# A change to a kernel

A Trainium2 kernel in raw Bass. Each change is traced through the code before it is run; then its result is given, and at the end why.

## The inputs

From the reference program:

~~~python
D_MODEL = 2048
BATCH = 1
SEQ = 256
DEPTH = 2
HEAD_DIM = 128
D_MIX = D_MODEL
N_HEADS_A = 10
N_HEADS_B = 6
N_HEADS_C = 8
N_HEADS_D = 8
IDX_HEADS = 16
IDX_DIM = 64
TOPK_MAX = 256
DILATED = ((128, 1), (512, 4), (2048, 16))
BLOCK = 128
ROPE_THETA = 10000.0
EPS = 1e-6
A_Q = N_HEADS_A * HEAD_DIM
IDX_Q = IDX_HEADS * IDX_DIM
B_W = N_HEADS_B * HEAD_DIM
C_W = N_HEADS_C * HEAD_DIM
D_W = N_HEADS_D * HEAD_DIM
SPLIT0 = (A_Q, HEAD_DIM, HEAD_DIM, IDX_Q, IDX_DIM, IDX_HEADS, B_W, B_W, B_W, D_MIX)
SPLIT1 = (C_W, C_W, C_W, D_W, D_W, D_W, N_HEADS_D, D_MIX)
IN0 = sum(SPLIT0)
IN1 = sum(SPLIT1)
F32 = jnp.float32
DEPTH_2 = 1
GDN_HEADS = 8
GDN_HEAD_DIM = 128
GDN_WIDTH = GDN_HEADS * GDN_HEAD_DIM
GDN_CONV = 4
GDN_CHUNK = 64
RWKV_HEAD_DIM = 64
RWKV_HEADS = 16
RWKV_WIDTH = RWKV_HEADS * RWKV_HEAD_DIM
RWKV_DECAY_LORA = 96
RWKV_ICLR_LORA = 96
RWKV_SHIFT_COLS = 3 * RWKV_WIDTH + RWKV_DECAY_LORA + RWKV_ICLR_LORA
RWKV_LN_EPS = 64e-5
S5_GROUP = 16
S5_WIDTH = 1024
def setup_inputs(seed=0):
    out = dict(first_inputs(seed))
    for name, value in second_inputs(seed + 1).items():
        if name != "x":
            out[name + "_2"] = value
    return out
def setup_inputs(seed=0):
    import zlib
    import numpy as np
    out = dict(_drawn_inputs(seed))
    spreads = {}
    factors = {}
    for name, (base, spread) in spreads.items():
        noise = np.random.default_rng([zlib.crc32(name.encode()), seed]).standard_normal(out[name].shape)
        drawn = base * np.exp(spread * noise) if base else spread * noise
        out[name] = __import__('jax').numpy.asarray(drawn.astype(out[name].dtype))
    for name, factor in factors.items():
        out[name] = (out[name] * factor).astype(out[name].dtype)
    return out
~~~

## The kernel

This version passes the check below. Parts that the changes do not touch are left out, as marked.

~~~python
from contextlib import ExitStack
import numpy as np
import concourse.bass as bass
from concourse import mybir
F32 = mybir.dt.float32
F32R = mybir.dt.float32r
ALU = mybir.AluOpType
ACT = mybir.ActivationFunctionType
AX_X = mybir.AxisListType.X
P = 128
SEQ = 256
MT = SEQ // P
D = 2048
EPS = 1e-6
NEG = -1.0e30
class Phase:
# ... lines 17 to 22 left out
    def sb(self, name, shape, dt=F32):
        return self.stack.enter_context(self.nc.sbuf_tensor(f"{self.name}_{name}", shape, dt))
    def ps(self, name, shape):
        bank = self.stack.enter_context(self.nc.psum_tensor(f"{self.name}_{name}", [P, 512], F32))
# ... lines 27 to 29 left out
    def sem(self, name):
        s = self.nc.alloc_semaphore(f"{self.name}_{name}")
        self.sems.append(s)
        return s
# ... lines 34 to 41 left out
        self.eng, self.sem, self.last = eng, sem, 0
# ... lines 43 to 51 left out
TN, KC = 512, 2
# ... lines 53 to 55 left out
        self.Wv, self.c0, self.w, self.KT, self.outv, self.aT = Wv, c0, w, KT, outv, aT
        self.rows = self.rows_in = self.squares = self.act_takes = self.dve_takes = self.scale = self.dest = None
class Stream:
# ... lines 59 to 69 left out
        self.stored = [ph.sem(f"stored{s}") for s in range(2)]
# ... lines 71 to 77 left out
    def add(self, W, out, cols=None, width=TN):
# ... lines 79 to 83 left out
        for c0 in range(lo, hi, width):
# ... lines 85 to 100 left out
    def _hi(self, act):
# ... lines 102 to 106 left out
        self.nc.scalar.copy(self.hi[:, c % RING, :, 0:t.w], self.raw[:, c % RAW, :, 0:t.w]).then_inc(self.hi_done, 1)
        self.n_hi += 1
    def _lo(self, dve):
# ... lines 110 to 112 left out
        self.nc.vector.tensor_tensor(self.lo[:, c % RING, :, 0:t.w], self.raw[:, c % RAW, :, 0:t.w],
                                     self.hi[:, c % RING, :, 0:t.w].bitcast(F32), ALU.subtract).then_inc(self.lo_done, 1)
# ... lines 115 to 121 left out
        for _ in range(n):
# ... lines 123 to 126 left out
    def sp_out(self, sp):
        while t := self.ended("sp"):
            s = t.n % 2
            if t.outv is not None:
                sp.wait_ge(self.staged[s], t.n // 2 + 1)
                src = self.stage[:, s, :, 0:t.w] if t.rows is None else t.rows[:, :, t.c0:t.c0 + t.w]
                sp.dma_start(t.outv[:, :, t.c0:t.c0 + t.w], src).then_inc(self.stored[s], 16)
    def act(self, act, n):
        for _ in range(n):
            self.act_out(act)
            self.at["act"] += 1
            while self.n_hi < min(len(self.chunks), self.at["act"] + AHEAD):
                self._hi(act)
    def act_out(self, act):
        while t := self.ended("act"):
# ... lines 142 to 144 left out
            elif t.rows is None:
                act.wait_ge(self.used, t.end)
                if t.dest is None and t.stores > 1:
                    act.wait_ge(self.stored[s], 16 * (t.stores - 1))
                act.wait_ge(self.scales, t.scale + 1)
                dest = self.stage[:, s, :, 0:t.w] if t.dest is None else t.dest
                for m in range(MT):
                    last = self.nc.scalar.activation(dest[:, m, :], self.acc[s][m][:, 0:t.w], ACT.Copy,
                                                     scale=self.row_scale[:, t.scale, m:m + 1])
# ... lines 154 to 157 left out
    def dve(self, dve, n):
        for _ in range(n):
            self.dve_out(dve)
            self.at["dve"] += 1
            while self.n_lo < min(len(self.chunks), self.at["dve"] + AHEAD):
                self._lo(dve)
    def dve_out(self, dve):
        while t := self.ended("dve"):
            if t.dve_takes:
                t.dve_takes(t)
            elif t.rows is not None:
                dve.wait_ge(self.used, t.end)
                dve.wait_ge(*t.rows_in)
                for m in range(MT):
                    r = t.rows[:, m, t.c0:t.c0 + t.w]
                    last = self.nc.vector.tensor_tensor(r, self.acc[t.n % 2][m][:, 0:t.w], r, ALU.add)
                last.then_inc(self.staged[t.n % 2], 1)
    def pe(self, pe, n):
        nc = self.nc
        for _ in range(n):
            c = self.at["pe"]
            t, k0 = self.chunks[c]
            s = t.n % 2
            if k0 == 0 and t.n >= 2:
                pe.wait_ge(self.staged[s], t.n // 2)
            pe.wait_ge(self.lo_done, c + 1)
            for k in range(k0, k0 + KC):
                for m in range(MT):
                    for a, b, first, end in ((0, self.hi, True, False), (0, self.lo, False, False), (1, self.hi, False, True)):
                        last = nc.tensor.matmul(self.acc[s][m][:, 0:t.w], t.aT[a][:, k, m * P:(m + 1) * P],
                                                b[:, c % RING, k - k0, 0:t.w],
                                                start=(k == 0 and first), stop=(k == t.KT - 1 and end))
            last.then_inc(self.used, 1)
            self.at["pe"] += 1
    def wait_stored(self, eng, tiles):
        for s in range(2):
            n = max((t.stores for t in tiles if t.n % 2 == s and t.outv is not None), default=0)
            if n:
                eng.wait_ge(self.stored[s], 16 * n)
# ... lines 197 to 201 left out
class Pace:
    def __init__(self, mm, n, points):
        self.mm, self.n, self.points = mm, n, points
        self.i = {"act": 0, "dve": 0, "pe": 0}
    def due(self, who):
        i = self.i[who]
        self.i[who] += 1
        return (i + 1) * self.n // self.points - i * self.n // self.points
    def pe(self, pe, points=1):
        self.mm.pe(pe, sum(self.due("pe") for _ in range(points)))
    def act(self, act, points=1):
        self.mm.act(act, sum(self.due("act") for _ in range(points)))
    def dve(self, dve, points=1):
        self.mm.dve(dve, sum(self.due("dve") for _ in range(points)))
class Steps:
    def __init__(self, eng, sem):
        self.eng, self.own, self.count = eng, sem, {}
    def link(self, ins):
        self.tell(ins, self.own)
    def tell(self, ins, sem, wait=True):
        n = self.count.get(id(sem), 0) + 1
        self.count[id(sem)] = n
        ins.then_inc(sem, 1)
        if wait:
            self.eng.wait_ge(sem, n)
class Turner:
    def __init__(self, nc, ph, ident, name="turn", banks=None):
        self.nc, self.ident = nc, ident
        self.bank = [b.rearrange("p (a b) -> p a b", a=4) for b in banks] if banks else [ph.ps(f"{name}{b}", [P, 4, P]) for b in range(2)]
        self.turned = ph.sem(f"{name}_turned")
        self.copied = ph.sem(f"{name}_copied")
# ... lines 233 to 239 stand in the diff
                pe.wait_ge(self.copied, self.n_pe - 1)
            for j, s in enumerate(srcs):
                rows, cols = s.shape[0], s.free_size()
                last = self.nc.tensor.transpose(self.bank[self.n_pe % 2][0:cols, j, 0:rows], s,
                                                self.ident[0:rows, 0:rows])
# ... lines 245 to 255 stand in the diff
            self.n_copy += 1
    def copy_hi(self, act, jobs, base=0):
        for j, (srcs, (hi, lo), ready) in enumerate(jobs, base):
            act.wait_ge(self.turned, j + 1)
            self.nc.scalar.copy(hi, self.bank[j % 2]).then_inc(self.hi_copied, 1)
    def copy_lo(self, dve, jobs, base=0):
        for j, (srcs, (hi, lo), ready) in enumerate(jobs, base):
            dve.wait_ge(self.hi_copied, j + 1)
            self.nc.vector.tensor_tensor(lo, self.bank[j % 2], hi.bitcast(F32), ALU.subtract).then_inc(self.copied, 1)
    def all_copied(self, eng, n):
        eng.wait_ge(self.copied, n)
class SoftmaxHeads:
    def __init__(self, nc, ph, ident, units):
        self.nc, self.ident, self.units = nc, ident, units
        self.lg_ps = [ph.ps(f"lg_ps{b}", [P, SEQ]) for b in range(2)]
        self.turner = Turner(nc, ph, ident)
# ... lines 272 to 279 left out
        (self.lg_full, self.lg_masked, self.lg_max, self.p_exp, self.p_counted, self.pT_full, self.pT_copied,
         self.o_full, self.o_recip, self.o_done) = (ph.sem(s) for s in (
             "lg_full", "lg_masked", "lg_max", "p_exp", "p_counted", "pT_full", "pT_copied", "o_full",
             "o_recip", "o_done"))
        self.counted = [sum(1 for x in units[:i + 1] if x.get("count") is not None) for i in range(len(units))]
    def p_ready(self, eng, u):
        if self.units[u].get("count") is not None:
            eng.wait_ge(self.p_counted, self.counted[u])
        else:
            eng.wait_ge(self.p_exp, u + 1)
    def tensor(self, pe, pace):
        nc, U = self.nc, self.units
        for u in range(len(U) + 3):
            if u < len(U):
                x = U[u]
                if x.get("ready"):
                    pe.wait_ge(*x["ready"])
# ... lines 297 to 323 left out
    def scalar(self, act, pace):
        nc, U = self.nc, self.units
        for u in range(len(U) + 3):
            if u < len(U):
# ... lines 328 to 333 left out
                nc.scalar.activation(self.p[:, u % 3, 0:ns], self.lg[:, u % 2, 0:ns], ACT.Exp,
                                     bias=self.nmx[:, u % 4:u % 4 + 1],
                                     accum_out=self.sm[:, u % 4:u % 4 + 1]).then_inc(self.p_exp, 1)
            v = u - 2
            if 0 <= v < len(U):
# ... lines 339 to 342 left out
                nc.scalar.copy(self.pT[:, v % 2, 0:n, :], self.pT_ps[:, 0:n, :]).then_inc(self.pT_copied, 1)
            pace.act(act)
    def vector(self, dve, pace):
        nc, U = self.nc, self.units
        for u in range(len(U) + 3):
            if u < len(U):
# ... lines 349 to 353 left out
                nc.vector.scalar_tensor_tensor(self.lg[:, u % 2, 0:ns], self.lg_ps[u % 2][:, 0:ns], x["scale"],
                                               x["mask"], x.get("op", ALU.mult), ALU.add).then_inc(self.lg_masked, 1)
# ... lines 356 to 376 left out
def seam(nc, name, C, mm, x, projected, behind, mixed=None, norms=(), rows_out=None, clear=None, early=None):
    NB, NN = D // TN, len(norms)
    with Phase(nc, name) as ph:
# ... lines 380 to 386 left out
        ident = ph.sb("ident", [P, P])
        gate_in, const_in, gw_in, silu, gated, res_in, squares, root, own, first_norm, normed, rows_done, rows_stored, cleared = (
            ph.sem(s) for s in ("gate_in", "const_in", "gw_in", "silu", "gated", "res_in", "squares", "root", "own", "first_norm",
                                "normed", "rows_done", "rows_stored", "cleared"))
        x_in = [ph.sem(f"x_in{g}") for g in range(NB)]
        turner = Turner(nc, ph, ident)
        factor = mm.n_scales
# ... lines 394 to 411 left out
        with nc.Block() as block:
# ... lines 413 to 447 left out
            def _(pe):
                def turn(j):
                    turner.turn(pe, plan[j])
# ... lines 451 to 608 left out
HD = 128
N_A, N_B, N_I, DI = 10, 6, 16, 64
TOPK = min(256, SEQ // 4)
EVEN_MIX = (N_A + 2) * HD + N_I * DI + DI + N_I + 3 * N_B * HD
C_KA = N_A * HD
C_VA = C_KA + HD
C_IQ = C_VA + HD
C_IK = C_IQ + N_I * DI
C_IW = C_IK + DI
C_QB = C_IW + N_I
# ... lines 619 to 621 left out
def even_mix(nc, name, C, mm, needed, values, behind, proj, y):
    SC = float(HD) ** -0.5
    with Phase(nc, name) as ph:
        pr = ph.sb("pr", [P, MT, EVEN_MIX])
# ... lines 626 to 632 left out
        ident = ph.sb("ident", [P, P])
        W = 2 * N_B * HD
# ... lines 635 to 639 left out
        qkT = ph.sb("qkT", [P, N_A + 1 + 2 * N_B, SEQ])
# ... lines 641 to 647 left out
        v_in, const_in, roped, dots_full, dots_relu, added, chosen, own_v, stored = (ph.sem(s) for s in (
            "v_in", "const_in", "roped", "dots_full", "dots_relu", "added", "chosen", "own_v", "stored"))
        prv = proj.rearrange("(m p) n -> p m n", p=P)
        def heads(m, c0, n, w=HD):
            return [pr[:, m, c0 + i * w:c0 + (i + 1) * w] for i in range(n)]
        jobs = []
        for m in range(MT):
            cols = slice(m * P, (m + 1) * P)
            srcs = heads(m, 0, N_A + 1) + heads(m, C_QB, 2 * N_B)
# ... lines 657 to 659 left out
            srcs = heads(m, C_IQ, N_I // 2) + [ikk[:, m, :]]
# ... lines 661 to 663 left out
        units = []
        for m in range(MT):
            ns = (m + 1) * P
            cols = slice(m * P, (m + 1) * P)
            for h in range(N_B):
                units.append(dict(q=qkT[:, N_A + 1 + h, cols], k=qkT[:, N_A + 1 + N_B + h, 0:ns], ns=ns, scale=SC,
                                  mask=band[:, m, 0:ns], count=count[:, m, 0:ns],
                                  v=[pr[:, j, C_VB + h * HD:C_VB + (h + 1) * HD] for j in range(m + 1)],
                                  out=pr[:, m, C_QB + h * HD:C_QB + (h + 1) * HD]))
        for m in range(MT):
            ns = (m + 1) * P
            cols = slice(m * P, (m + 1) * P)
            for h in range(N_A):
                units.append(dict(q=qkT[:, h, cols], k=qkT[:, N_A, 0:ns], ns=ns, scale=SC,
                                  mask=sel[:, m, 0:ns],
# ... lines 679 to 681 left out
        turner = soft.turner
        dots = [(m, h) for m in range(MT) for h in range(N_I)]
        n_all = ticks(behind)
        n_load, n_rope, n_dots, n_top, n_end = 6, n_all // 2, n_all // 8, n_all // 10, n_all // 10
# ... lines 686 to 688 left out
        soft_pace = Pace(mm, n_all - n_rope - n_dots - n_top - n_end, len(units) + 3)
        with nc.Block() as block:
# ... lines 691 to 699 left out
            def _(pool):
                mm.wait_stored(pool, needed)
                for m in range(MT):
                    pool.dma_start(pr[:, m, 0:C_VB], prv[:, m, 0:C_VB]).then_inc(x_in[m], 16)
                mm.wait_stored(pool, values)
                pool.dma_start(pr[:, :, C_VB:EVEN_MIX], prv[:, :, C_VB:EVEN_MIX]).then_inc(v_in, 16)
                yv = y.rearrange("(m p) n -> p m n", p=P)
                pool.wait_ge(soft.o_done, MT * N_B)
                pool.dma_start(yv[:, :, N_A * HD:D], pr[:, :, C_QB:C_QB + N_B * HD]).then_inc(stored, 16)
                done = MT * N_B
                for m, h0, h1 in ((0, 0, N_A), (1, 0, N_A // 2), (1, N_A // 2, N_A)):
                    done += h1 - h0
                    pool.wait_ge(soft.o_done, done)
                    pool.dma_start(yv[:, m, h0 * HD:h1 * HD], pr[:, m, h0 * HD:h1 * HD]).then_inc(stored, 16)
                pool.wait_ge(stored, 64)
            @block.tensor
            def _(pe):
# ... lines 717 to 731 left out
                pe.wait_ge(v_in, 16)
# ... lines 733 to 735 left out
            def _(act):
                mm.act_out(act)
                mm.act(act, n_rope)
                turner.copy(act, jobs)
                for n, (m, h) in enumerate(dots):
# ... lines 741 to 744 left out
                    nc.scalar.activation(relu[:, n % 4, 0:ns], soft.lg_ps[n % 2][:, 0:ns], ACT.Relu,
                                         scale=float(DI) ** -0.5).then_inc(dots_relu, 1)
                    dots_pace.act(act)
                mm.act(act, n_top)
                soft.scalar(act, soft_pace)
                mm.act(act, n_end)
            @block.vector
            def _(dve):
                st = Steps(dve, own_v)
# ... lines 754 to 756 left out
                for m in range(MT):
                    dve.wait_ge(x_in[m], 16)
                    for c0, n, w, co, si in ((0, N_A + 1, HD, cos, sin), (C_QB, 2 * N_B, HD, cos, sin),
                                             (C_IQ, N_I + 1, DI, cosi, sini)):
                        hw = w // 2
                        x = pr[:, m, c0:c0 + n * w].rearrange("p (h d) -> p h d", h=n)
                        a, b = x[:, :, 0:hw], x[:, :, hw:w]
                        cb = co[:, m, :].unsqueeze(1).broadcast_to([P, n, hw])
                        sb_ = si[:, m, :].unsqueeze(1).broadcast_to([P, n, hw])
# ... lines 766 to 771 left out
                        V.tensor_tensor(a, tv[0], tv[1], ALU.subtract)
                        st.link(V.tensor_tensor(b, tv[2], tv[3], ALU.add))
                        rope_pace.dve(dve)
                    V.tensor_scalar(iw[:, m, :], pr[:, m, C_IW:C_IW + N_I], float(N_I) ** -0.5, None, ALU.mult)
                    st.tell(V.tensor_copy(ikk[:, m, :].rearrange("p (a d) -> p a d", a=2),
                                          pr[:, m, C_IK:C_IK + DI].unsqueeze(1).broadcast_to([P, 2, DI])), roped)
                for n, (m, h) in enumerate(dots):
# ... lines 779 to 791 left out
                    for _ in range(TOPK // 8):
                        st.link(V.max(top8[:, :], s))
                        st.link(V.match_replace(s, top8[:, :], s, TAKEN))
                        top_pace.dve(dve)
                    st.link(V.tensor_scalar(s, s, TAKEN / 2, None, ALU.is_lt))
                    st.link(V.tensor_scalar(s, s, -NEG, NEG, ALU.mult, ALU.add))
                    st.link(V.tensor_tensor(sel[:, m, 0:ns], s, causal[:, m, 0:ns], ALU.add))
                dve.sem_inc(chosen, 1)
                soft.vector(dve, soft_pace)
                mm.dve(dve, n_end)
N_C, N_D = 8, 8
C_QC, C_KC, C_VC = 0, N_C * HD, 2 * N_C * HD
C_QD, C_KD, C_VD = 3 * N_C * HD, 3 * N_C * HD + N_D * HD, 3 * N_C * HD + 2 * N_D * HD
C_FL = 3 * (N_C + N_D) * HD
ODD_MIX = C_FL + N_D
# ... lines 807 to 813 stand in the diff
        causal = ph.sb("causal", [P, MT, SEQ])
        before = ph.sb("before", [P, P])
        upto = ph.sb("upto", [P, P])
        after = ph.sb("after", [P, P])
        ones = ph.sb("ones", [P, P])
        pick = ph.sb("pick", [N_D, N_D, P])
        ident = ph.sb("ident", [P, P])
        bf = ph.sb("bf", [P, N_D])
        lf = ph.sb("lf", [P, MT, N_D])
        e1 = ph.sb("e1", [P, MT, N_D])
# ... lines 824 to 842 stand in the diff
            for h in range(N_D):
                units.append(dict(q=qkT[:, 2 * N_C + h, m * P:(m + 1) * P], k=qkT[:, 2 * N_C + N_D + h, 0:ns],
                                  ns=ns, scale=cum[:, m, h:h + 1], op=ALU.add, mask=causal[:, m, 0:ns],
                                  extra=(pick[:, h, :], ncT[:, 0:ns]),
                                  v=[pr[:, j, C_VD + h * HD:C_VD + (h + 1) * HD] for j in range(m + 1)],
                                  out=pr[:, m, C_QD + h * HD:C_QD + (h + 1) * HD]))
        soft = SoftmaxHeads(nc, ph, ident, units)
# ... lines 850 to 858 stand in the diff
                mm.sp_out(sp)
                sp.dma_start(bf[:, :], bcast_rows(b_f)).then_inc(const_in, 16)
                sp.dma_start(causal[:, :, :], C["causal"].rearrange("(m p) n -> p m n", p=P)).then_inc(const_in, 16)
                for t, c in ((before, "before"), (upto, "upto"), (after, "after"), (ones, "ones"), (ident, "ident")):
                    sp.dma_start(t[:, :], C[c]).then_inc(const_in, 16)
                sp.dma_start(pick[:, :, :], C["pick"].rearrange("a (b c) -> a b c", b=N_D)).then_inc(const_in, 16)
                mm.sp(sp, n_all)
# ... lines 866 to 878 stand in the diff
                    done += h1 - h0
                    pool.wait_ge(soft.o_done, done)
                    pool.dma_start(yv[:, m, (N_C + h0) * HD:(N_C + h1) * HD],
                                   pr[:, m, C_QD + h0 * HD:C_QD + h1 * HD]).then_inc(stored, 16)
                pool.wait_ge(stored, 64)
            @block.tensor
# ... lines 885 to 936 stand in the diff
                mm.pe(pe, n_end)
            @block.scalar
            def _(act):
# ... lines 940 to 972 stand in the diff
            @block.vector
            def _(dve):
# ... lines 975 to 1026 stand in the diff
G_H, G_W = 8, 1024
R_H, R_D, R_W, R_LORA = 16, 64, 1024, 96
R_FEAT = 3 * R_W + 2 * R_LORA
S_W, S_G, S_C, S_N = 1024, 64, 16, 64
O_GZ = 3 * G_W
O_GB = O_GZ + G_W
O_GA = O_GB + G_H
O_RF = O_GA + G_H
O_RZ = O_RF + R_FEAT
O_SU = O_RZ + R_W
O_SZ = O_SU + S_W
O_GL = O_SZ + S_W
N_IN = O_GL + 3 * D
QUAD = 4
LEVELS = (2, 4, 8, 16, 32, 64)
class Inverter:
    def __init__(self, nc, ph, joins, banks):
# ... lines 1044 to 1046 left out
        self.x_full, self.x_done, self.y_full, self.y_done, self.t_full, self.t_done = (ph.sem(s) for s in (
            "inv_x_full", "inv_x_done", "inv_y_full", "inv_y_done", "inv_t_full", "inv_t_done"))
    def tensor(self, pe, rnd, lT, m, mT, ident, pace):
        nc, L, HW = self.nc, len(LEVELS), P // 2
        for l, b in enumerate(LEVELS):
# ... lines 1052 to 1079 left out
    def vector(self, dve, rnd, m, pace):
        V, L, HW = self.nc.vector, len(LEVELS), P // 2
        for l, b in enumerate(LEVELS):
            for i in range(2):
                dve.wait_ge(self.x_full, (rnd * L + l) * 2 + i + 1)
                j = self.joins[:, l, :].unsqueeze(1).broadcast_to([P, QUAD, HW])
# ... lines 1086 to 1088 left out
            for i in range(2):
                dve.wait_ge(self.y_full, (rnd * L + l) * 2 + i + 1)
                even = m[i].rearrange("p (n two b) -> p n two b", two=2, b=b)[:, :, 0, :]
                V.tensor_tensor(even, even, self.yb[i][:, 0:QUAD * HW].rearrange("p (n b) -> p n b", b=b),
                                ALU.subtract).then_inc(self.y_done, 1)
            pace.dve(dve)
    def scalar(self, act, rnd, mT, pace):
        for l in range(len(LEVELS)):
            pace.act(act)
            pace.act(act)
            for i in range(2):
                act.wait_ge(self.t_full, (rnd * len(LEVELS) + l) * 2 + i + 1)
                self.nc.scalar.copy(mT[i], self.tb[i]).then_inc(self.t_done, 1)
    def finished(self, eng, rnd):
        eng.wait_ge(self.t_done, 2 * len(LEVELS) * (rnd + 1))
def heads4(ap):
    return ap.rearrange("p (h s) -> p h s", h=QUAD)
def gdn(nc, name, C, mm, needed, behind, proj, conv_w, a_log, dt_bias, norm_w, out):
    H, CH = G_H, MT
    NQ = H // QUAD
    with Phase(nc, name) as ph:
# ... lines 1110 to 1128 left out
        ident = ph.sb("ident", [P, P])
        upto = ph.sb("upto", [P, P])
        ones = ph.sb("ones", [P, P])
# ... lines 1132 to 1147 left out
        S = ph.sb("S", [P, Q4])
# ... lines 1149 to 1156 left out
        s = {n: ph.sem(n) for n in names}
        part_in = [s["q_in"], s["k_in"], s["v_in"]]
        bank = [ph.ps(f"bank{i}", [P, 512]) for i in range(4)]
        turner = Turner(nc, ph, ident, banks=bank[2:4])
# ... lines 1161 to 1163 left out
        n_all = ticks(behind)
        pace = Pace(mm, n_all, 6 + NU + 3 + 4 * MT + NQ * (4 * MT + 2 * len(LEVELS)) + 6)
        jobs = []
# ... lines 1167 to 1172 left out
        with nc.Block() as block:
# ... lines 1174 to 1200 left out
            def _(act):
# ... lines 1202 to 1212 left out
                for u in range(NU + 3):
                    if u < NU:
# ... lines 1215 to 1217 left out
                        for c in range(2):
                            A(cv[:, u % 4, c, :], bank[u % IN_BANKS][:, c * SEQ:(c + 1) * SEQ], ACT.Copy,
                              scale=cw[:, 3, 2 * u + c:2 * u + c + 1]).then_inc(s["first_tap"], 1)
# ... lines 1221 to 1223 left out
                    if u >= 3:
                        v = u - 3
                        act.wait_ge(s["back_full"], v + 1)
                        p, c0 = v * 2 * P // G_W, v * 2 * P % G_W
# ... lines 1228 to 1263 left out
            def _(pe):
# ... lines 1265 to 1307 left out
                for q in range(NQ):
# ... lines 1309 to 1342 left out
                    for m in range(MT):
# ... lines 1344 to 1358 left out
                        ob = bank[3 - m]
# ... lines 1360 to 1375 left out
            def _(dve):
                V = nc.vector
                st = Steps(dve, s["own_v"])
                W = G_W
# ... lines 1380 to 1474 left out
                        st.tell(V.tensor_tensor(lm, heads4(bank[1]), lo, ALU.mult), s["l_done"])
# ... lines 1476 to 1524 left out
def rwkv_prepare(nc, name, C, mm, needed, behind, padded, mu, w0, w_up, a0, a_up, k_k, k_a, r_k, al, be, ka, rh, vv, bonus, carry):
    NF = R_FEAT
    W = R_W
    HB = [(0, 512), (512, 1024)]
    with Phase(nc, name) as ph:
# ... lines 1530 to 1534 left out
        ident = ph.sb("ident", [P, P])
# ... lines 1536 to 1555 left out
        bank = [ph.ps(f"bank{i}", [P, 512]) for i in range(4)]
        turner = Turner(nc, ph, ident, banks=bank[0:2])
        jobs = [([ft[:, m, 3 * W:3 * W + R_LORA], ft[:, m, 3 * W + R_LORA:NF]], lT[:, m, :, :], (s["tanh"], m + 1))
                for m in range(MT)]
        PR, before = (padded[i:i + SEQ, O_RF:O_RF + NF] for i in (1, 0))
        n_all = ticks(behind)
        pace = Pace(mm, n_all, 28)
        with nc.Block() as block:
# ... lines 1564 to 1637 left out
            def _(pe):
                T = nc.tensor
                def turn(m):
                    if m:
                        pe.wait_ge(s["c_read"], m)
                    turner.turn(pe, jobs[m:m + 1])
# ... lines 1644 to 1680 left out
                st = Steps(dve, s["own_v"])
# ... lines 1682 to 1746 left out
def rwkv(nc, name, C, mm, needed, behind, proj, al, be, ka, rh, vv, bonus, carry, lnx_w, lnx_b, out, early):
    W, CH = R_W, MT
# ... lines 1749 to 1751 left out
    with Phase(nc, name) as ph:
        tok = {n: ph.sb(n, [P, MT, W]) for n in ("be", "ka", "vv")}
        src = ph.sb("src", [P, 2, W])
# ... lines 1755 to 1758 left out
        ident = ph.sb("ident", [P, P])
# ... lines 1760 to 1779 left out
        bank = [ph.ps(f"bank{i}", [P, 512]) for i in range(4)]
        turner = Turner(nc, ph, ident, banks=bank[2:4])
        inv = Inverter(nc, ph, joins, bank)
        jobs = []
# ... lines 1784 to 1789 left out
        n_all = ticks(behind)
# ... lines 1791 to 1925 left out
                st = Steps(dve, s["own_v"])
# ... lines 1927 to 2012 left out
JJ = S_W // P
PC = 2 * S_C
GROUP = NJ // 4
def s5_tables(nc, name, C, mm, behind, a_re, a_im, log_dt, b_re, b_im, c_re, c_im, out):
    levels = [1, 2, 4, 8, 16, 32, 64, 128]
    with Phase(nc, name) as ph:
# ... lines 2019 to 2037 left out
        CT = ph.sb("CT", [P, 3, JJ, P])
        parity = ph.sb("parity", [P, 4])
        ident = ph.sb("ident", [P, P])
# ... lines 2041 to 2046 left out
        stored = [ph.sem(f"stored{i}") for i in range(2)]
        turner = Turner(nc, ph, ident)
        jobs_p = [([prm[:, i, :] for i in g], par[:, g[0]:g[-1] + 1, :], (s["prm_ready"], 1)) for g in ((0, 1, 2, 3), (4,))]
        jobs_c = [([cp[:, k, g + i, :] for i in range(4)], CT[:, k, g:g + 4, :], (s["bc_ready"], 1)) for k in range(3) for g in range(0, JJ, 4)]
# ... lines 2051 to 2053 left out
        n_all = ticks(behind)
# ... lines 2055 to 2116 left out
                st = Steps(dve, s["own_v"])
# ... lines 2118 to 2199 left out
        self.ph, self.tiles, self.tables, self.d, self.C = ph, tiles, tables, d, C
# ... lines 2201 to 2203 left out
        self.ident = ph.sb("ident", [P, P])
        self.u = ph.sb("u", [P, MT, S_W])
        self.dd = ph.sb("dd", [P, S_W])
        self.const_in, self.skip_in = ph.sem("const_in"), ph.sem("skip_in")
# ... lines 2208 to 2217 left out
def s5_scan(nc, C, mm, rows, behind, out):
    SLOTS, TG = 3, 4
    ph, mag, BT, CT, ident, u, dd = rows.ph, rows.mag, rows.BT, rows.CT, rows.ident, rows.u, rows.dd
# ... lines 2221 to 2229 left out
    s = {n: ph.sem(n) for n in ("scaled", "step", "bu_full", "q_done", "y_step", "y_out",
                                "y_act", "stored")}
# ... lines 2232 to 2234 left out
    turner = Turner(nc, ph, ident, banks=yb)
    jobs = [([u[:, m, (g + i) * P:(g + i + 1) * P] for i in range(4)], uT[:, g:g + 4, m * P:(m + 1) * P], mm.taken(rows.tiles[g // 4]))
# ... lines 2237 to 2239 left out
    n_all = ticks(behind)
# ... lines 2241 to 2365 left out
        self.ph, self.yg, self.C = ph, yg, C
        self.yt = ph.sb("yt", [P, MT, S_W])
        self.ident = ph.sb("ident", [P, P])
# ... lines 2369 to 2372 left out
def tail(nc, name, mm, early, glu, branch, last, proj, oa, ob, glu_b, gate_b, x, norm, out):
    K, NBR = S_W, 3
    KT, TILES = K // P, D // TN
    ORDER = (0, 2, 1)
    SLOTS = 3
    with Phase(nc, name) as ph:
        yt, ident, y_in = early.yt, early.ident, early.y_in
# ... lines 2380 to 2399 left out
        turner = Turner(nc, ph, ident)
# ... lines 2401 to 2406 left out
        jobs_c = operand(z, 0, KT, bT[2], (oc_done, 1))
# ... lines 2408 to 2453 left out
                def turn(i):
                    turner.turn(pe, plan[i])
# ... lines 2456 to 2622 left out
    oa, ob, yg = (scratch(n, [SEQ, 1024]) for n in ("oa", "ob", "yg"))
# ... lines 2624 to 2626 left out
        mm = Stream(nc, ph, D)
# ... lines 2628 to 2672 left out
    before = dist >= 0
# ... lines 2674 to 2691 left out
    odd = (r // S_C % 2).astype(f)
# ... lines 2693 to 2711 left out
~~~

## The check

Each version is built for the chip and then run in the instruction-level simulator with its race detector on. The run must end, and the outputs must be finite and agree with the reference within bounds. A version can fail by a data race, a semaphore race, a deadlock, NaN or inf, wrong values, a read of memory that it has not written, or a refusal by the build. The simulator fills memory that was never written with NaN and refuses most reads of bytes that still belong to an earlier tile.

## Change 1, to the kernel above

~~~diff
--- before.py
+++ after.py
@@ -233,7 +233,7 @@
         self.hi_copied = ph.sem(f"{name}_hi_copied")
         self.n_pe = self.n_copy = 0
     def turn(self, pe, jobs):
-        for srcs, dst, ready in jobs:
+        for srcs, dst, ready, *_ in jobs:
             if ready:
                 pe.wait_ge(*ready)
             if self.n_pe >= 2:
@@ -245,11 +245,13 @@
             last.then_inc(self.turned, 1)
             self.n_pe += 1
     def copy(self, eng, jobs):
-        for srcs, dst, ready in jobs:
+        for srcs, dst, ready, *factor in jobs:
             eng.wait_ge(self.turned, self.n_copy + 1)
             rows, cols = srcs[0].shape[0], srcs[0].free_size()
             src = self.bank[self.n_copy % 2][0:cols, 0:len(srcs), 0:rows]
-            if eng is self.nc.scalar:
+            if factor:
+                self.nc.scalar.activation(dst, src, ACT.Copy, scale=factor[0]).then_inc(self.copied, 1)
+            elif eng is self.nc.scalar:
                 self.nc.scalar.copy(dst, src).then_inc(self.copied, 1)
             else:
                 self.nc.vector.tensor_copy(dst, src).then_inc(self.copied, 1)
@@ -807,7 +809,8 @@
 def odd_mix(nc, name, C, mm, needed, values, behind, proj, b_f, y):
     SC = float(HD) ** -0.5
     ZW = SEQ + P
-    NB = 2
+    NP = N_C // 2
+    LEVELS_C = 2 * NP + 4
     with Phase(nc, name) as ph:
         pr = ph.sb("pr", [P, MT, ODD_MIX])
         qkT = ph.sb("qkT", [P, 2 * N_C + 2 * N_D, SEQ])
@@ -824,19 +827,20 @@
         cum = ph.sb("cum", [P, MT, N_D])
         ncT = ph.sb("ncT", [N_D, SEQ])
         z = ph.sb("z", [P, 2, ZW])
-        az = ph.sb("az", [P, 2, ZW])
         ez = ph.sb("ez", [P, 2, ZW])
-        ls = ph.sb("ls", [P, 2, ZW])
-        w = ph.sb("w", [P, 2, ZW])
-        (c_in, d_in, f_in, v_in, const_in, ready, pre, abs_, exp_, cum_full, cum_done, z_full, z_out, l_abs, l_exp, l_ln, l_done,
-         r_full, w_arg, w_exp, w_done, oc_full, oc_done, own_v, stored, scaled, z_copied) = (ph.sem(s) for s in (
-             "c_in", "d_in", "f_in", "v_in", "const_in", "ready", "pre", "abs", "exp", "cum_full", "cum_done", "z_full", "z_out", "l_abs",
-             "l_exp", "l_ln", "l_done", "r_full", "w_arg", "w_exp", "w_done", "oc_full", "oc_done", "own_v",
-             "stored", "scaled", "z_copied"))
+        sp_ = ph.sb("sp", [P, 2, ZW])
+        w = ph.sb("w", [P, 2, 2, ZW])
+        (c_in, d_in, f_in, vc_in, v_in, const_in, ready, pre, abs_, exp_, ln_, cum_full, cum_done, z_full, z_copied, l_abs, l_exp,
+         l_ln, l_done, r_full, w_arg, w_exp, w_done, oc_full, oc_done, own_v, stored) = (ph.sem(s) for s in (
+             "c_in", "d_in", "f_in", "vc_in", "v_in", "const_in", "ready", "pre", "abs", "exp", "ln", "cum_full", "cum_done", "z_full",
+             "z_copied", "l_abs", "l_exp", "l_ln", "l_done", "r_full", "w_arg", "w_exp", "w_done", "oc_full", "oc_done", "own_v",
+             "stored"))
         jobs_c, jobs_d = ([([pr[:, m, c + (g + i) * HD:c + (g + i + 1) * HD] for i in range(4)],
-                            qkT[:, h0 + g:h0 + g + 4, m * P:(m + 1) * P], (scaled, n + 1))
-                           for m in range(MT) for c, h0 in ((q, h), (k, h + nh)) for g in range(0, nh, 4)]
-                          for n, (q, k, h, nh) in enumerate(((C_QC, C_KC, 0, N_C), (C_QD, C_KD, 2 * N_C, N_D))))
+                            qkT[:, h0 + g:h0 + g + 4, m * P:(m + 1) * P], (arrived, 16), factor)
+                           for c, h0, factor in ((q, h, SC), (k, h + nh, 1.0)) for g in range(0, nh, 4) for m in range(MT)]
+                          for arrived, q, k, h, nh in ((c_in, C_QC, C_KC, 0, N_C), (d_in, C_QD, C_KD, 2 * N_C, N_D)))
+        turns = [j[i:i + 4] for j in (jobs_c, jobs_d) for i in (0, 4)]
+        diagonal = lambda t: t.rearrange("p h (b n) -> p h b n", n=P)[:, :, ::2, :]
         units = []
         for m in range(MT):
             ns = (m + 1) * P
@@ -850,9 +854,9 @@
         turner = soft.turner
         zb, rb, ob = soft.lg_ps, soft.pT_ps.tensor, soft.o_ps.tensor
         n_all = ticks(behind)
-        n_turn, n_d, n_c, n_end = 8, 5, n_all * 3 // 8, n_all // 10
-        c_pace = Pace(mm, n_c, N_C + 3)
-        soft_pace = Pace(mm, n_all - n_turn - n_d - n_c - n_end, len(units) + 3)
+        n_turn, n_between, n_c, n_end = 4, 1, 20, 4
+        c_pace = Pace(mm, n_c, LEVELS_C)
+        soft_pace = Pace(mm, n_all - n_turn - n_between * len(turns) - n_c - n_end, len(units) + 3)
         with nc.Block() as block:
             @block.sync
             def _(sp):
@@ -866,13 +870,13 @@
             @block.gpsimd
             def _(pool):
                 prv = proj.rearrange("(m p) n -> p m n", p=P)
-                mm.wait_stored(pool, needed)
-                for c0, c1, arrived in ((0, C_QD, c_in), (C_QD, C_VD, d_in), (C_FL, ODD_MIX, f_in)):
+                for c0, c1, arrived in ((0, C_VC, c_in), (C_QD, C_VD, d_in), (C_VC, C_QD, vc_in), (C_FL, ODD_MIX, f_in)):
+                    mm.wait_stored(pool, [t for t in needed if t.c0 < c1 and c0 < t.c0 + t.w])
                     pool.dma_start(pr[:, :, c0:c1], prv[:, :, c0:c1]).then_inc(arrived, 16)
                 mm.wait_stored(pool, values)
                 pool.dma_start(pr[:, :, C_VD:C_FL], prv[:, :, C_VD:C_FL]).then_inc(v_in, 16)
                 yv = y.rearrange("(m p) n -> p m n", p=P)
-                pool.wait_ge(oc_done, MT * N_C)
+                pool.wait_ge(oc_done, NP)
                 pool.dma_start(yv[:, :, 0:N_C * HD], pr[:, :, C_QC:C_QC + N_C * HD]).then_inc(stored, 16)
                 done = 0
                 for m, h0, h1 in ((0, 0, N_D), (1, 0, N_D // 2), (1, N_D // 2, N_D)):
@@ -885,52 +889,61 @@
             def _(pe):
                 mm.pe(pe, n_turn)
                 pe.wait_ge(const_in, 128)
-                turner.turn(pe, jobs_c)
-                mm.pe(pe, n_d)
-                turner.turn(pe, jobs_d)
+                for jobs in turns:
+                    turner.turn(pe, jobs)
+                    mm.pe(pe, n_between)
                 turner.all_copied(pe, len(jobs_c) + len(jobs_d))
-                pe.wait_ge(ready, 1)
-                nc.tensor.matmul(rb[:, 0:N_D], upto[:, :], lf[:, 0, :], start=True, stop=True)
-                nc.tensor.matmul(rb[:, N_D:2 * N_D], ones[:, :], lf[:, 0, :], start=True, stop=False)
-                nc.tensor.matmul(rb[:, N_D:2 * N_D], upto[:, :], lf[:, 1, :], start=False, stop=True).then_inc(cum_full, 1)
-                pe.wait_ge(cum_done, 1)
-                for m in range(MT):
-                    last = nc.tensor.transpose(ob[0:N_D, m * P:(m + 1) * P], cum[:, m, :], ident[:, :])
-                last.then_inc(cum_full, 1)
-                pe.wait_ge(cum_done, 2)
-                for i in range(N_C + 3):
-                    h = i
-                    if h < N_C:
-                        q, k = qkT[:, h, :], qkT[:, N_C + h, :]
-                        b = zb[h % 2].tensor
-                        if h >= 2:
-                            pe.wait_ge(z_copied, h - 1)
-                        nc.tensor.matmul(b[:, 0:SEQ], k[:, 0:P], q, start=True, stop=True)
-                        nc.tensor.matmul(b[:, SEQ:ZW], k[:, P:SEQ], q[:, P:SEQ], start=True, stop=True).then_inc(z_full, 1)
-                    h = i - 1
-                    if 0 <= h < N_C:
-                        pe.wait_ge(l_done, h + 1)
-                        b = rb
-                        if h >= 1:
-                            pe.wait_ge(w_arg, h)
-                        l = ls[:, h % 2, :]
-                        nc.tensor.matmul(b[:, 0:P], after[:, :], l[:, 0:P], start=True, stop=True)
-                        nc.tensor.matmul(b[:, P:SEQ], after[:, :], l[:, P:SEQ], start=True, stop=False)
-                        nc.tensor.matmul(b[:, P:SEQ], ones[:, :], l[:, SEQ:ZW], start=False, stop=True)
-                        nc.tensor.matmul(b[:, SEQ:ZW], after[:, :], l[:, SEQ:ZW], start=True, stop=True).then_inc(r_full, 1)
-                    h = i - 2
-                    if 0 <= h < N_C:
-                        pe.wait_ge(w_done, h + 1)
-                        b = ob
-                        if h >= 1:
-                            pe.wait_ge(oc_done, MT * h)
-                        ww = w[:, h % 2, :]
-                        v = [pr[:, j, C_VC + h * HD:C_VC + (h + 1) * HD] for j in range(MT)]
-                        nc.tensor.matmul(b[:, 0:HD], ww[:, 0:P], v[0], start=True, stop=True)
-                        nc.tensor.matmul(b[:, HD:2 * HD], ww[:, P:SEQ], v[0], start=True, stop=False)
-                        nc.tensor.matmul(b[:, HD:2 * HD], ww[:, SEQ:ZW], v[1], start=False, stop=True).then_inc(oc_full, 1)
+                for level in range(LEVELS_C):
+                    i, odd = level // 2, level % 2
+                    if level == 2:
+                        pe.wait_ge(ready, 1)
+                        nc.tensor.matmul(ob[:, 0:N_D], upto[:, :], lf[:, 0, :], start=True, stop=True)
+                        nc.tensor.matmul(ob[:, N_D:2 * N_D], ones[:, :], lf[:, 0, :], start=True, stop=False)
+                        nc.tensor.matmul(ob[:, N_D:2 * N_D], upto[:, :], lf[:, 1, :], start=False, stop=True).then_inc(cum_full, 1)
+                    if level == 3:
+                        pe.wait_ge(cum_done, 1)
+                        for m in range(MT):
+                            last = nc.tensor.transpose(ob[0:N_D, m * P:(m + 1) * P], cum[:, m, :], ident[:, :])
+                        last.then_inc(cum_full, 1)
+                    for s in range(2 if not odd else 0):
+                        if 1 <= i <= NP:
+                            n = 2 * (i - 1) + s
+                            pe.wait_ge(l_done, i)
+                            if n >= 1:
+                                pe.wait_ge(w_arg, n)
+                            l = sp_[:, s, :]
+                            nc.tensor.matmul(rb[:, 0:P], after[:, :], l[:, 0:P], start=True, stop=True)
+                            nc.tensor.matmul(rb[:, P:SEQ], after[:, :], l[:, P:SEQ], start=True, stop=False)
+                            nc.tensor.matmul(rb[:, P:SEQ], ones[:, :], l[:, SEQ:ZW], start=False, stop=True)
+                            nc.tensor.matmul(rb[:, SEQ:ZW], after[:, :], l[:, SEQ:ZW], start=True, stop=True).then_inc(r_full, 1)
+                        if i < NP:
+                            h = 2 * i + s
+                            q, k = qkT[:, h, :], qkT[:, N_C + h, :]
+                            b = zb[s].tensor
+                            if i:
+                                pe.wait_ge(z_copied, h - 1)
+                                pe.wait_ge(l_abs, h - 1)
+                            nc.tensor.matmul(b[:, 0:SEQ], k[:, 0:P], q, start=True, stop=True)
+                            nc.tensor.matmul(b[:, SEQ:ZW], k[:, P:SEQ], q[:, P:SEQ], start=True, stop=True).then_inc(z_full, 1)
+                    if not odd and 2 <= i:
+                        p = i - 2
+                        pe.wait_ge(vc_in, 16)
+                        pe.wait_ge(w_done, p + 1)
+                        if p:
+                            pe.wait_ge(oc_done, p)
+                        else:
+                            pe.wait_ge(cum_done, 2)
+                        for s in range(2):
+                            h = 2 * p + s
+                            ww = w[:, p % 2, s, :]
+                            v = [pr[:, j, C_VC + h * HD:C_VC + (h + 1) * HD] for j in range(MT)]
+                            o = [ob[:, (2 * m + s) * HD:(2 * m + s + 1) * HD] for m in range(MT)]
+                            nc.tensor.matmul(o[0], ww[:, 0:P], v[0], start=True, stop=True)
+                            nc.tensor.matmul(o[1], ww[:, P:SEQ], v[0], start=True, stop=False)
+                            last = nc.tensor.matmul(o[1], ww[:, SEQ:ZW], v[1], start=False, stop=True)
+                        last.then_inc(oc_full, 1)
                     c_pace.pe(pe)
-                pe.wait_ge(oc_done, MT * N_C)
+                pe.wait_ge(oc_done, NP)
                 pe.wait_ge(w_arg, N_C)
                 pe.wait_ge(v_in, 16)
                 soft.tensor(pe, soft_pace)
@@ -940,33 +953,36 @@
                 mm.act_out(act)
                 A = nc.scalar.activation
                 mm.act(act, n_turn)
-                turner.copy(act, jobs_c)
-                mm.act(act, n_d)
-                turner.copy(act, jobs_d)
-                act.wait_ge(pre, 1)
-                A(e1[:, :, :], lf[:, :, :], ACT.Abs).then_inc(abs_, 1)
-                act.wait_ge(abs_, 1)
-                A(e1[:, :, :], e1[:, :, :], ACT.Exp, scale=-1.0).then_inc(exp_, 1)
-                act.wait_ge(exp_, 1)
-                A(e1[:, :, :], e1[:, :, :], ACT.Ln, bias=1.0).then_inc(abs_, 1)
-                for i in range(N_C + 3):
-                    h = i
-                    if h < N_C:
-                        s = h % 2
-                        act.wait_ge(z_full, h + 1)
-                        act.wait_ge(z_copied, h + 1)
-                        if h >= 2:
-                            act.wait_ge(l_done, h - 1)
-                        A(az[:, s, :], z[:, s, :], ACT.Abs).then_inc(l_abs, 1)
-                        act.wait_ge(l_abs, h + 1)
-                        A(ez[:, s, :], az[:, s, :], ACT.Exp, scale=-1.0).then_inc(l_exp, 1)
-                        act.wait_ge(l_exp, h + 1)
-                        A(ez[:, s, :], ez[:, s, :], ACT.Ln, bias=1.0).then_inc(l_ln, 1)
-                    h = i - 1
-                    if 0 <= h < N_C:
-                        s = h % 2
-                        act.wait_ge(w_arg, h + 1)
-                        A(w[:, s, :], w[:, s, :], ACT.Exp).then_inc(w_exp, 1)
+                for jobs in turns:
+                    turner.copy(act, jobs)
+                    mm.act(act, n_between)
+                for level in range(LEVELS_C):
+                    i, odd = level // 2, level % 2
+                    if not odd:
+                        if i == 0:
+                            act.wait_ge(pre, 1)
+                            A(e1[:, :, :], lf[:, :, :], ACT.Abs).then_inc(abs_, 1)
+                            act.wait_ge(abs_, 1)
+                            A(e1[:, :, :], e1[:, :, :], ACT.Exp, scale=-1.0).then_inc(exp_, 1)
+                        if i < NP:
+                            if i:
+                                act.wait_ge(l_done, i)
+                            for s in range(2):
+                                act.wait_ge(z_full, 2 * i + s + 1)
+                                A(ez[:, s, :], zb[s].tensor[:, 0:ZW], ACT.Abs).then_inc(l_abs, 1)
+                            act.wait_ge(l_abs, 2 * (i + 1))
+                            A(ez[:, :, :], ez[:, :, :], ACT.Exp, scale=-1.0).then_inc(l_exp, 1)
+                        if 1 <= i <= NP:
+                            p = i - 1
+                            act.wait_ge(w_arg, 2 * (p + 1))
+                            ww = w[:, p % 2, :, :]
+                            A(ww, ww, ACT.Exp).then_inc(w_exp, 1)
+                    elif i < NP:
+                        if i == 0:
+                            act.wait_ge(exp_, 1)
+                            A(e1[:, :, :], e1[:, :, :], ACT.Ln, bias=1.0).then_inc(ln_, 1)
+                        act.wait_ge(l_exp, i + 1)
+                        A(ez[:, :, :], ez[:, :, :], ACT.Ln, bias=1.0).then_inc(l_ln, 1)
                     c_pace.act(act)
                 soft.scalar(act, soft_pace)
                 mm.act(act, n_end)
@@ -975,52 +991,50 @@
                 st = Steps(dve, own_v)
                 V = nc.vector
                 mm.dve(dve, n_turn)
-                for arrived, q, n, ticked in ((c_in, C_QC, N_C, n_d), (d_in, C_QD, N_D, 0)):
-                    dve.wait_ge(arrived, 16)
-                    c = pr[:, :, q:q + n * HD]
-                    st.tell(V.tensor_scalar(c, c, SC, None, ALU.mult), scaled)
-                    mm.dve(dve, ticked)
+                mm.dve(dve, n_between * len(turns))
                 dve.wait_ge(f_in, 16)
                 dve.wait_ge(const_in, 128)
-                st.tell(V.tensor_tensor(lf[:, :, :], pr[:, :, C_FL:C_FL + N_D], bf[:, :].unsqueeze(1).broadcast_to([P, MT, N_D]), ALU.add), pre)
-                dve.wait_ge(abs_, 2)
-                st.tell(V.scalar_tensor_tensor(lf[:, :, :], lf[:, :, :], 0.0, e1[:, :, :], ALU.min, ALU.subtract), ready)
-                dve.wait_ge(cum_full, 1)
-                st.tell(V.tensor_copy(cum[:, :, :], rb[:, 0:MT * N_D].rearrange("p (m h) -> p m h", m=MT)), cum_done)
-                dve.wait_ge(cum_full, 2)
-                st.tell(V.tensor_scalar(ncT[:, :], ob[0:N_D, 0:SEQ], -1.0, None, ALU.mult), cum_done)
-                for i in range(N_C + 3):
-                    h = i
-                    if h < N_C:
-                        s = h % 2
-                        dve.wait_ge(z_full, h + 1)
-                        if h >= 2:
-                            dve.wait_ge(w_exp, h - 1)
-                        st.tell(V.tensor_copy(z[:, s, :], zb[s].tensor[:, 0:ZW]), z_copied)
-                        if h >= 2:
-                            dve.wait_ge(r_full, h - 1)
-                        st.link(V.tensor_scalar(ls[:, s, :], z[:, s, :], -1.0, 0.0, ALU.mult, ALU.min))
-                        dve.wait_ge(l_ln, h + 1)
-                        st.link(V.tensor_tensor(ls[:, s, :], ls[:, s, :], ez[:, s, :], ALU.subtract))
-                        d0, d1 = ls[:, s, 0:P], ls[:, s, SEQ:ZW]
-                        V.tensor_tensor(d0, d0, before[:, :], ALU.mult)
-                        st.tell(V.tensor_tensor(d1, d1, before[:, :], ALU.mult), l_done)
-                    h = i - 1
-                    if 0 <= h < N_C:
-                        s = h % 2
-                        dve.wait_ge(r_full, h + 1)
-                        if h >= 2:
-                            dve.wait_ge(oc_full, h - 1)
-                        st.tell(V.tensor_tensor(w[:, s, :], rb[:, 0:ZW], z[:, s, :], ALU.add), w_arg)
-                        dve.wait_ge(w_exp, h + 1)
-                        d0, d1 = w[:, s, 0:P], w[:, s, SEQ:ZW]
-                        V.tensor_tensor(d0, d0, before[:, :], ALU.mult)
-                        st.tell(V.tensor_tensor(d1, d1, before[:, :], ALU.mult), w_done)
-                    h = i - 2
-                    if 0 <= h < N_C:
-                        dve.wait_ge(oc_full, h + 1)
-                        for m in range(MT):
-                            st.tell(V.tensor_copy(pr[:, m, C_QC + h * HD:C_QC + (h + 1) * HD], ob[:, m * HD:(m + 1) * HD]), oc_done)
+                mask = before[:, :].unsqueeze(1).unsqueeze(2).broadcast_to([P, 2, 2, P])
+                for level in range(LEVELS_C):
+                    i, odd = level // 2, level % 2
+                    if level == 0:
+                        st.tell(V.tensor_tensor(lf[:, :, :], pr[:, :, C_FL:C_FL + N_D], bf[:, :].unsqueeze(1).broadcast_to([P, MT, N_D]), ALU.add), pre)
+                    if level == 1:
+                        dve.wait_ge(ln_, 1)
+                        st.tell(V.scalar_tensor_tensor(lf[:, :, :], lf[:, :, :], 0.0, e1[:, :, :], ALU.min, ALU.subtract), ready)
+                    if level == 2:
+                        dve.wait_ge(cum_full, 1)
+                        st.tell(V.tensor_copy(cum[:, :, :], ob[:, 0:MT * N_D].rearrange("p (m h) -> p m h", m=MT)), cum_done)
+                    if level == 3:
+                        dve.wait_ge(cum_full, 2)
+                        st.tell(V.tensor_scalar(ncT[:, :], ob[0:N_D, 0:SEQ], -1.0, None, ALU.mult), cum_done)
+                    for s in range(2 if not odd else 0):
+                        if 1 <= i <= NP:
+                            p = i - 1
+                            dve.wait_ge(r_full, 2 * p + s + 1)
+                            if p >= 2 and s == 0:
+                                dve.wait_ge(oc_full, p - 1)
+                            st.tell(V.tensor_tensor(w[:, p % 2, s, :], z[:, s, :], rb[:, 0:ZW], ALU.subtract), w_arg)
+                        if i < NP:
+                            dve.wait_ge(z_full, 2 * i + s + 1)
+                            st.tell(V.tensor_copy(z[:, s, :], zb[s].tensor[:, 0:ZW]), z_copied)
+                    if not odd and 2 <= i:
+                        p = i - 2
+                        dve.wait_ge(oc_full, p + 1)
+                        c0 = C_QC + 2 * p * HD
+                        st.tell(V.tensor_copy(pr[:, :, c0:c0 + 2 * HD], ob[:, :].rearrange("p (m n) -> p m n", m=MT)), oc_done)
+                    if odd and 1 <= i <= NP:
+                        p = i - 1
+                        dve.wait_ge(w_exp, p + 1)
+                        d = diagonal(w[:, p % 2, :, :])
+                        st.tell(V.tensor_tensor(d, d, mask, ALU.mult), w_done)
+                    if odd and i < NP:
+                        dve.wait_ge(l_ln, i + 1)
+                        if i:
+                            dve.wait_ge(r_full, 2 * i)
+                        st.link(V.scalar_tensor_tensor(sp_[:, :, :], z[:, :, :], 0.0, ez[:, :, :], ALU.max, ALU.add))
+                        d = diagonal(sp_)
+                        st.tell(V.tensor_tensor(d, d, mask, ALU.mult), l_done)
                     c_pace.dve(dve)
                 soft.vector(dve, soft_pace)
                 mm.dve(dve, n_end)
~~~

### Trace

1. Hunks in order.
- `Turner.turn`: jobs may carry extra fields.
- `Turner.copy`: a job with a factor is copied by a ScalarE `activation` with `scale=factor[0]`.
- `NP = 4`, `LEVELS_C = 12` replace `NB`; `ZW = 384`.
- `az`, `ls` go; `sp_` [P,2,384] is new; `w` becomes [P,2,2,384]; semaphores `vc_in`, `ln_` are new, `scaled`, `z_out` go.
- Jobs wait on `(arrived, 16)` and carry `SC` or 1.0; new `turns` and `diagonal`.
- Pace counts: 4, 1, 20, 4.
- Pool: four loads, each behind its own `wait_stored`; the store waits `oc_done >= NP`.
- PE, ACT and DVE: the head loop becomes a level loop over head pairs; `cum` moves from `rb` to `ob`; ACT takes `Abs` directly from `zb[s]`; DVE's scaling of q goes.

2. Jobs. `jobs_c` holds 2 x 2 x 2 = 8 jobs, the first four q with `SC`, the last four k with 1.0; `jobs_d` likewise. `turns` gives four groups of four, and PE and ACT walk them in the same order, so `n_pe` and `n_copy` match. `all_copied(pe, 16)` equals the 16 increments. The scale now lands on `qkT`, the only place q is read from. ScalarE reading PSUM and writing fp32 SBUF is legal.

3. Loads. `c_in` covers columns 0:2048 (q and k of C), `d_in` 3072:5120, `vc_in` 2048:3072, `f_in` 6144:6152. Each semaphore has one DMA and a wait of 16. PE waits `vc_in` before reading `v`. The filter keeps every tile of `needed` that overlaps the columns; `wait_stored` waits on the largest `t.stores` of each slot. The lines that set `t.stores` are left out.

4. Does DVE's write to `pr[:, :, c0:c0 + 2*HD]` overtake PE's transposes of those columns? It waits `oc_full`, raised by PE after `all_copied`, so the transposes have finished. The Pool store waits `oc_done >= 4`, one increment per pair p = 0..3.

5. Pace. PE issues 4 ticks, then 1 after each turn group; ACT mirrors that; DVE issues 4 + 4 ticks before `wait_ge(f_in, 16)`. The sum 4 + 4 + 20 + soft + 4 equals `n_all` on all three engines. Whether Pool's waits are met within DVE's first 8 ticks depends on which tiles `needed` and `behind` hold, and those lines are left out.

6. Liveness of the level loop. Level 0: PE raises `z_full` 1, 2; DVE raises `pre`, `z_copied` 1, 2; ACT raises `abs_`, `exp_`, `l_abs` 1, 2, `l_exp` 1. Level 1: ACT `ln_`, `l_ln` 1; DVE `ready`, `l_done` 1. Level 2: PE `cum_full` 1, `r_full` 1, then z of h = 2 behind `z_copied >= 1`, `l_abs >= 1`, then `w_arg >= 1`, which DVE gives after `r_full >= 1`. Level 4: PE waits `w_done >= 1` (DVE level 3) and `cum_done >= 2` (DVE level 3). Level 10, p = 3: `w_done >= 4` from DVE level 9, `oc_done >= 3` from level 8. Totals: `w_arg` 8 = `N_C`, `oc_done` 4. Every wait here names an earlier or same-level producer, so no cycle shows.

7. Bank `ob`. The cum matmuls write `ob[:, 0:16]`; DVE copies after `cum_full >= 1`; the transposes wait `cum_done >= 1`; DVE reads after `cum_full >= 2`; p = 0 waits `cum_done >= 2`; p > 0 waits `oc_done >= p`. The four outputs are `o[m]` at (2m+s)*128, ending at column 512, one bank. The s = 0 group in columns 256:384 closes before the `start=True` of s = 1, and the Trainium skill, "PSUM — Partial Sum Buffer", states that this flag clears bits and leaves data. DVE's rearrange gives m the columns 256m:256m+256, holding heads 2p and 2p+1 in order. Layout correct.

8. Bank `rb`. Write n waits `w_arg >= n`, DVE's read of write n-1; DVE waits `r_full >= 2p+s+1`. Strict alternation holds.

9. SBUF reuse. `z[:, s]` is read by the subtraction and then overwritten by the copy on DVE, with `st.tell` waiting between. `sp_` is rewritten after `r_full >= 2*i`, all PE reads of pair i-1. `ez` is rewritten after `l_done >= i`. `w[:, p%2]` is rewritten after `oc_full >= p-1`, raised by PE after both heads of pair p-2. ACT's chains wait `abs_`, `exp_`, `l_abs`, `l_exp`. All ordered.

10. Values. Old `ls = min(-z,0) - ez`; new `sp_ = max(z,0) + ez`, its negative. So `rb` changes sign and `z - rb` equals the old `rb + z`. `diagonal` splits 384 into b = 3 blocks, and `::2` takes columns 0:128 and 256:384, the old `d0` and `d1`, shape [P,2,2,128] like `mask`. `diagonal(sp_)` calls `rearrange` on the tile handle without a slice; whether the builder accepts it is not shown by a printed line.

11. Banks `zb[s]`, write side. PE's write of h = 2i+s waits `z_copied >= h-1` and `l_abs >= h-1`; for h = 2 that is 1 and 1, both reads of h = 0. The last reads are ordered before `soft.tensor` through `l_done >= 4`, which follows `l_ln` 4. Closed.

12. Banks `zb[s]`, read side. Before the change ACT waited `z_copied >= h+1` and read the SBUF copy `z`; only DVE read the bank. That wait is removed. Now ACT runs `act.wait_ge(z_full, 2*i+s+1)` then `A(ez[:, s, :], zb[s].tensor[:, 0:ZW], ACT.Abs)`, and DVE runs `dve.wait_ge(z_full, 2*i+s+1)` then `V.tensor_copy(z[:, s, :], zb[s].tensor[:, 0:ZW])`. Does anything order them? At level 0, s = 0, ACT's earlier waits are `pre`, `abs_`, `z_full >= 1`; DVE's are `f_in`, `const_in`, its own `pre`, `z_full >= 1`. ACT never waits on `z_copied`, DVE never on `l_abs`. At level 4, ACT adds `l_done >= 2`, from DVE level 3, before the copies of level 4; DVE adds `r_full` and `oc_full`, from PE. Level 6 is alike. So two engines read the same bank, all four quadrants, columns 0:384, released by one increment. The Trainium skill, "PSUM — Partial Sum Buffer", states that ScalarE and VectorE on one bank and quadrant at once raise `PSUM_COLLISION`, read against read included, and that colliding readers mostly get wrong data. This is an unordered pair for every head h = 0..7.

13. Space. `az` and `ls` free 2 x 3072 bytes, `sp_` adds 3072, `w` grows by 3072: no net change per partition. No PSUM tensor is added.

14. Weighing. Steps 2 to 11 close counts, layout, signs and reuse; steps 3, 5 and 10 leave unseen lines on which nothing is rested. The one fault in printed lines is step 12: no semaphore orders the ScalarE `Abs` and the VectorE copy on `zb[0]`, first at level 0, and the missing edge holds on every schedule. Some doubt remains on whether the detector reports a conflict between two reads of a bank. The forecast is a PSUM bank conflict reported as a data race.

Verdict before the run: it fails with a data race (chance of passing: 27 in 100).

### Result

The version failed with a data race.

~~~text
PsumBankConflict: PSUM bank conflict (core 0): Activation READ(odd_lg_ps0) and the earlier DVE READ(odd_lg_ps0) both use PSUM bank 4, partitions 0-31, and nothing orders them: the earlier instruction is DVE instruction #757 and engine Activation is only synchronized with DVE instructions through #756.
Prior Instruction I-8890 : DVE TensorCopy wait:S[odd_z_full]>=1 out=[dt.float32@odd_z_set:[[768, 128], [1, 384]]] in=[dt.float32@odd_lg_ps0_set:[[512, 128], [1, 384]]]  update:S[odd_z_copied]++1
Current Instruction I-8604 : ACT Activation wait:S[odd_z_full]>=1 out=[dt.float32@odd_ez_set:[[768, 128], [1, 384]]] in=[dt.float32@odd_lg_ps0_set:[[512, 128], [1, 384]], 0, 1, 0] func=ActivationFunctionType.Abs  update:S[odd_l_abs]++1
~~~

## Trying a fix

Step 12 found this: ACT I-8604 is the level-0 `Abs`, DVE I-8890 (#757) the `z` copy, both on odd_lg_ps0 behind z_full >= 1. ACT, synchronized only through #756, needs z_copied >= 2i+s+1, the removed wait, which covers both banks at every level.

~~~diff
--- before.py
+++ after.py
@@ -970,4 +970,5 @@
                             for s in range(2):
                                 act.wait_ge(z_full, 2 * i + s + 1)
+                                act.wait_ge(z_copied, 2 * i + s + 1)
                                 A(ez[:, s, :], zb[s].tensor[:, 0:ZW], ACT.Abs).then_inc(l_abs, 1)
                             act.wait_ge(l_abs, 2 * (i + 1))
~~~

Each `Abs` now starts after the DVE copy of its own head, and PE's rewrite already waits for both readers. The copy depends on `z_full`, `r_full`, `oc_full` and ACT results of earlier levels, never on the same level's `Abs`, so no cycle appears. `z_copied` reaches 8, the last count waited for. No space is added. The remaining risk is a fault later in the level loop that the first message hid, or a value error. Chance of passing: 90 in 100.

The patched version passed the check.

The run confirms that ordering `Abs` behind the DVE copy closes the conflict on both `zb` banks and the check found no further fault behind it; the patched version was not run on a chip. The patch cures the fault and keeps ACT's direct reading of PSUM. It gives up the overlap of the two reads of one head, which the bank forbids. The `z_full` wait before it is now implied.

## Why change 1 failed

The rule is that two engines may not access one PSUM bank and quadrant unordered, since ScalarE and VectorE there at once collide, read against read included; it comes from the message and agrees with the Trainium skill, "PSUM — Partial Sum Buffer". By that page a chip would be harmed when the reads overlap.

Before the change, `act.wait_ge(z_copied, h + 1)` and ACT's read of the SBUF tile `z` left DVE the only reader of the bank in that loop.

The trace in hindsight. Step 12 decided it, down to the level and head at which the check stopped. The result settles the doubt of step 14: the detector reports a read against a read on one bank. Step 10's doubt is settled too, since `diagonal(sp_)` was built, and the values of the patched version agreed with the reference. Steps 3 and 5 left open what rests on left-out lines (`t.stores`, the tiles of `needed` and `behind`); the passing run found no fault there. The trace named no second fault, and the run of the patched version showed none.

To carry over. When a change makes one engine access a PSUM bank that another engine also accesses in the same quadrant, as ScalarE's `Abs` does here beside VectorE's copy, check that something orders the two accesses, even if both are reads; a shared wait on the matmul's semaphore releases both together and orders neither against the other.
